# A change to a kernel

A Trainium2 kernel in raw Bass. Each change is traced through the code before it is run; then its result is given, and at the end why.

## The inputs

From the reference program:

~~~python
D_MODEL = 1024
BATCH = 1
SEQ = 256
DEPTH = 1
D_MIX = D_MODEL
D_NSA = D_MIX // 2
D_CONV = D_MIX - D_NSA
HEAD_DIM = 64
N_HEADS = D_NSA // HEAD_DIM
N_KV = 2
REP = N_HEADS // N_KV
KV_W = N_KV * HEAD_DIM
N_GATES = 3 * N_HEADS
D_IN = D_NSA + 6 * KV_W + N_GATES + 3 * D_CONV
L_CMP = 32
S_CMP = 16
L_SLC = 64
N_SEL = 16
WINDOW = 512
Q_BLOCK = 128
CMP_HIDDEN = 256
CONV_W = 3
D_FF = 2816
N_BUCKETS = 32
MAX_DIST = 128
RMS_EPS = 1e-6
NEG = -1e30
FORCE_BONUS = 1e4
N_META = 16
CONV_CH = 512
CONV_KERNEL = 31
RWKV_WIDTH = 512
RWKV_HEAD = 64
RWKV_HEADS = RWKV_WIDTH // RWKV_HEAD
RANK_W = 64
RANK_A = 64
RANK_G = 128
N_BRANCH = 2
SHIFT_TOTAL = 3 * RWKV_WIDTH + RANK_W + RANK_A + RANK_G
IN_SPLITS = [CONV_CH, 2 * CONV_CH, 2 * CONV_CH + SHIFT_TOTAL]
IN_TOTAL = 2 * CONV_CH + SHIFT_TOTAL + N_BRANCH * D_MODEL
RWKV_SPLITS = [RWKV_WIDTH, 2 * RWKV_WIDTH, 3 * RWKV_WIDTH, 3 * RWKV_WIDTH + RANK_W, 3 * RWKV_WIDTH + RANK_W + RANK_A]
PEER_HEADS = 8
PEER_NKEYS = 128
def setup_inputs(seed=0):
    out = dict(first_inputs(seed))
    for name, value in second_inputs(seed + 1).items():
        if name != "x":
            out[name + "_2"] = value
    return out
def setup_inputs(seed=0):
    import zlib
    import numpy as np
    out = dict(_drawn_inputs(seed))
    spreads = {}
    factors = {'g_mix_2': 6.993,
     'conv_b_2': 64.0,
     'conv_ln_g_2': 64.0,
     'conv_ln_b_2': 64.0,
     'w_up_2': 64.0,
     'a0_2': 4.683,
     'a_up_2': 4.959,
     'k_k_2': 64.0,
     'k_a_2': 7.468,
     'gn_g_2': 64.0,
     'gn_b_2': 64.0,
     'g_ffn_2': 42.656,
     'g_final_2': 31.536,
     'conv_w_2': 3.877,
     'w_conv_out_2': 3.268,
     'w0_2': 6.573,
     'w_q_2': 5.719,
     'sub_keys_2': 5.628,
     'expert_u_2': 6.911,
     'expert_v_2': 5.537}
    for name, (base, spread) in spreads.items():
        noise = np.random.default_rng([zlib.crc32(name.encode()), seed]).standard_normal(out[name].shape)
        drawn = base * np.exp(spread * noise) if base else spread * noise
        out[name] = jnp.asarray(drawn.astype(out[name].dtype))
    for name, factor in factors.items():
        out[name] = (out[name] * factor).astype(out[name].dtype)
    return out
~~~

## The kernel

This version passes the check below. Parts that the changes do not touch are left out, as marked.

~~~python
import numpy as np
import concourse.bass as bass
import concourse.mybir as mybir
from contextlib import ExitStack
P = 128
D = 1024
KD = D // P
TX = 256
N_META = 16
T2 = TX + N_META
TW = KD * P
RING = 3
BODY = 6
# ... lines 14 to 31 left out
NE = 128
# ... lines 33 to 83 left out
def bass_transformer_pair(nc, x_t, meta_t, kept, first, second, rel, w1_in, w1_cmp, w1_out, w1_ffn,
                          w2_in, w2_mid, w2_out, w2_q, w2_sub, experts, g_row, out_t, bias_rows):
    with ExitStack() as ctx:
# ... lines 87 to 91 left out
        w_hi = sb("w_hi", [P, RING, TW], F32R)
        w_lo = sb("w_lo", [P, RING, TW], F32R)
        kept_sb = sb("kept_sb", [P, N_KEPT])
        hx = sb("hx", [P, KD, T2])
        x_hi = sb("x_hi", [P, KD, T2], F32R)
        x_lo = sb("x_lo", [P, KD, T2], F32R)
# ... lines 98 to 103 left out
        psum = ctx.enter_context(nc.psum_tensor("psum", [P, 8, 512], F32))
# ... lines 105 to 114 left out
        hx1 = hx[:, :, N_META:T2]
# ... lines 116 to 173 left out
        tiles_used = sem("tiles_used")
# ... lines 175 to 216 left out
        ffn_gelu = sem("ffn_gelu")
        ffn_taps = sem("ffn_taps")
        ffn_copied = sem("ffn_copied")
        out_stored = sem("out_stored")
        at[0] = 0
        z2 = room(22, T2 + 1)
        alpha = room(4, T2)
        beta = room(4, T2)
        kappa = room(4, T2)
        rho = room(4, T2)
        beta_end = room(4, T2)
        kappa_end = room(4, T2)
        bonus = room(4, T2)
        gmul = room(4, T2)
        glu = room(4, T2 + TAPS - 1)
        conv_y = room(4, T2)
        chunk_decay = room(4, NCH)
        tm = room(2, 4 * P)
        scratch0 = at[0]
        gram = [room(7, 4, P) for _ in range(2)]
        ycol = [room(4, P) for _ in range(2)]
        f_t = room(4, 8 * HD)
        g_c = room(4, 8 * HD)
        state = room(4, 3, HD)
        top1 = at[0]
        stay = tm[:, 0, 0:14]
        tm_kappa = carve(8 * (T2 + 1), 8, 2, HD)
        tm_beta = carve(8 * (T2 + 1) + 8 * P, 8, 2, HD)
        G_L, G_LT, G_MT, G_L2, G_L2T, G_QT, G_RT = range(7)
        G_L4, G_L4T, G_L8T = G_L, G_LT, G_MT
# ... lines 247 to 252 stand in the diff
        stack_gram = lambda a: gram[0][:, a, 0, :]
        stack_y = ycol[0][:, 0, :]
        stack_v = tm[:, 1, 0:HD]
        stack_o = tm[:, 0, 0:HD]
        stack_in = rms[:, 0:4 * HD].rearrange("p (n k) -> p n k", n=4)
        side = lambda x: slice(x * HD, (x + 1) * HD)
        by_pair = lambda v: v.rearrange("p (r n) -> p r n", r=4)
        values = lambda r: g_c.rearrange("p a (r n) -> p a r n", r=4)[:, :, r:r + 2, :]
        group = lambda tg: (tg * P, min(P, T2 - tg * P))
        at[0] = scratch0
        delta = room(14, T2)
        at[0] = scratch0
        logdec = room(4, T2)
        cum = room(4, T2)
        a_gate = room(4, T2)
        kk = room(4, T2)
        k_new = room(4, T2)
        b_vec = room(4, T2)
        e_cum = room(4, T2)
        e_prev = room(4, T2)
        e_neg = room(4, T2)
        e_end = room(4, T2)
        assert max(at[0], top1) <= NE * TX - N_SECOND
        sqf = sq[:, :, :].rearrange("p a b -> p (a b)")
        sq4 = sqf[:, 0:4 * T2].rearrange("p (a b) -> p a b", a=4)
        e_t = sqf[:, 0:4 * P].rearrange("p (a b) -> p a b", a=4)
        o_in = sqf[:, 4 * P:8 * P].rearrange("p (a b) -> p a b", a=4)
        o_all = sqf[:, 8 * P:8 * P + 4 * T2].rearrange("p (a b) -> p a b", a=4)
        at[0] = scratch0
        gn_d = room(4, T2)
# ... lines 283 to 285 left out
        gate_z = z2[:, 0:16, 1:TX + 1]
# ... lines 287 to 308 left out
        GT = 15
# ... lines 310 to 375 left out
        f_ready = sem("f_ready")
# ... lines 377 to 391 left out
        gate_sig = sem("gate_sig")
# ... lines 393 to 414 left out
        def by_head(bank):
            return bank.rearrange("p (h t) -> p h t", h=4)
# ... lines 417 to 423 left out
        B_IN2, B_MID, B_OUT2, B_Q, B_EXP = base[3:]
# ... lines 425 to 427 left out
        def split_high(act, n, i=None, per=BODY):
            act.wait_ge(tile_landed[n % RING], trip(16 * (n // RING + 1), i, 16 * per // RING))
            if n >= RING:
                act.wait_ge(tiles_used, trip(n - RING + 1, i, per))
            act.activation(w_hi[:, n % RING, :], ring[:, n % RING, :], ACT.Copy).then_inc(high_ready, 1)
# ... lines 433 to 437 left out
        def split_low(eng, n, i=None, slots=(0, 1), per=BODY):
            if n % RING in slots:
                eng.wait_ge(high_ready, trip(n + 1, i, per))
                eng.tensor_tensor(w_lo[:, n % RING, :], ring[:, n % RING, :], w_hi[:, n % RING, :].bitcast(F32),
                                  ALU.subtract).then_inc(low_ready2 if n % RING == 2 else low_ready, 1)
        def tile_split(pe, n, i=None, per=BODY):
            low_wait(pe, n, i, per)
            return n % RING
        X_NORM0, X_MIX, X_NORM2, X_NORM4, X_BRANCH, X_MERGED, X_RAW5, X_NORM5 = range(8)
        B_V = B_EXP + NE
        branch_in = lambda q: conv_y[:, 2 * q:2 * q + 2, N_META:T2] if q < 2 else mid[:, 2 * q - 4:2 * q - 2, :]
# ... lines 449 to 458 left out
        def _(sp):
            sp.dma_start(hx1, x_t).then_inc(x_loaded, 16)
            sp.dma_start(hx[:, :, 0:N_META], meta_t).then_inc(meta_loaded, 16)
# ... lines 462 to 499 left out
        def _(pool):
# ... lines 501 to 508 left out
            def pool_splits(n0, n1):
                n0 += (2 - n0) % RING
                count = (n1 - n0 + RING - 1) // RING
                trips = count // 2
                if trips > 1:
                    with pool.Fori(0, trips) as i:
                        for k in range(2):
                            split_low(pool, n0 + RING * k, i, (2,))
                for k in range(2 * trips if trips > 1 else 0, count):
                    split_low(pool, n0 + RING * k, None, (2,))
# ... lines 519 to 526 left out
            pool_splits(B_IN2 + 17, B_MID + 10)
# ... lines 528 to 538 left out
            pool_splits(B_MID + 10, B_EXP + 2)
# ... lines 540 to 542 left out
            FILLED = [(a, min(1024, SCORE0 - a)) for a in range(E0 * TX, SCORE0, 1024)]
# ... lines 544 to 546 left out
            n0 = 2 + 3 * len(FILLED)
            pool_splits(B_EXP + n0, B_EXP + 62)
# ... lines 549 to 556 left out
        def _(pe):
            def norm_pe(n, width, bank):
                for k in range(KD):
                    pe.wait_ge(norm_squares, KD * n + k + 1)
                    mm = pe.matmul(psum[:, bank, 0:width], const("ones"), sq[:, k, 0:width],
                                   start=(k == 0), stop=(k == KD - 1))
                mm.then_inc(norm_sums, 1)
            def project(slot, dst, width, chunks=range(KD), t0=0, first=None):
                n = 0
                for k in chunks:
                    if first is not None:
                        pe.wait_ge(x_split, 4 * first + k // 2 + 1)
                    for w, x in ((w_hi, x_hi), (w_hi, x_lo), (w_lo, x_hi)):
                        mm = pe.matmul(dst, w[:, slot, k * P:(k + 1) * P], x[:, k, t0:t0 + width],
# ... lines 571 to 576 left out
            def down(slot, par):
                for m in range(KD):
                    for w, h in ((w_hi, h_hi), (w_hi, h_lo), (w_lo, h_hi)):
                        mm = pe.matmul(psum[:, 4 + m // 2, (m % 2) * TX:(m % 2 + 1) * TX], w[:, slot, m * P:(m + 1) * P],
# ... lines 581 to 589 left out
            def in1(k, i=None):
                slot = tile_split(pe, B_IN1 + k, i)
                pe.wait_ge((in1_even, in1_odd)[k % 2], trip(k // 2 + 1, i, 3))
                project(slot, psum[:, k % BODY, 0:TX], TX, first=None if k else X_NORM0).then_inc(tiles_used, 1)
# ... lines 594 to 684 left out
            def turn(gi, b, src, rows):
                bank = 5 + batches[0] % 2
                if batches[0] >= 2:
                    pe.wait_ge(turned_copied, batches[0] - 1)
                for i in range(REP):
                    mm = pe.transpose(psum[0:rows, bank, i * P:(i + 1) * P], src(i), const("ident"))
# ... lines 691 to 730 left out
            for m in range(KD):
                slot = tile_split(pe, B_OUT1 + m)
                if m >= 4:
                    pe.wait_ge(out1_ready, m - 3)
                project(slot, psum[:, m % 4, 0:TX], TX, first=None if m else X_MIX).then_inc(tiles_used, 1)
# ... lines 736 to 739 left out
            def ffn_up(j, k0, i=None):
                for half in range(2):
                    slot = tile_split(pe, B_FFN + k0 + half, i)
                    bank = 2 * (j % 2) + half
# ... lines 744 to 747 left out
                    project(slot, psum[:, bank, 0:TX], TX, first=X_NORM2 if j + half == 0 else None).then_inc(tiles_used, 1)
            def ffn_down(j, k0, i=None):
                slot = tile_split(pe, B_FFN + k0, i)
                pe.wait_ge(hidden_low, j + 1 if i is None else i * 2 + (j + 1))
                return down(slot, j % 2)
            ffn_up(0, 0)
            with pe.Fori(0, (NF - 2) // 2) as i:
                for s in range(2):
                    ffn_up(s + 1, 2 + 3 * s, i)
                    ffn_down(s, 4 + 3 * s, i).then_inc(tiles_used, 1)
            ffn_up(NF - 1, 3 * NF - 4)
            ffn_down(NF - 2, 3 * NF - 2).then_inc(tiles_used, 1)
            ffn_down(NF - 1, 3 * NF - 1).then_inc(tiles_used, 1)
            norm_pe(3, TX, 0)
            norm_pe(4, T2, 7)
            def in2(s):
                slot = tile_split(pe, B_IN2 + s)
# ... lines 765 to 768 left out
                project(slot, psum[:, s % 4, 0:T2], T2, first=X_NORM4 if s == 0 else None).then_inc(tiles_used, 1)
            def low_rank(n):
# ... lines 771 to 774 left out
                for m in range(4):
                    if n:
                        pe.wait_ge(up_ready, 4 * n - 3 + m)
                    pe.matmul(psum[:, 4 + m, 0:T2], colv(w, m * P, (m + 1) * P)[lo:hi], z2[lo:hi, src, 1:T2 + 1],
                              start=True, stop=True).then_inc(up_sum, 1)
            def head_sums(src, bank, done):
                for m in range(4):
                    mm = pe.matmul(psum[32 * m:32 * m + 32, bank, 0:T2], const("headones")[:, 0:P:4], src[:, m, :],
                                   start=True, stop=True)
                mm.then_inc(done, 1)
            def head_spread(src, bank, done):
                for m in range(4):
                    mm = pe.matmul(psum[:, bank + m, 0:T2], colv("headrows")[32 * m:32 * m + 32], src[32 * m:32 * m + 32],
                                   start=True, stop=True)
                mm.then_inc(done, 1)
            for s in range(22):
                in2(s)
                if 3 <= s < 6:
                    low_rank(s - 3)
                if s == 7:
                    pe.wait_ge(kk_squares, 1)
                    pe.wait_ge(up_ready, 12)
                    head_sums(sq4, 4, kk_sum)
                if s == 10:
                    pe.wait_ge(kk_formed, KK_INVERSE)
                    head_spread(rms[:], 4, kk_spread)
                if s == 12:
                    pe.wait_ge(bonus_in, 1)
                    pe.wait_ge(kk_formed, KK_UNIT)
                    for m in range(4):
                        mm = pe.matmul(psum[:, 4 + m, 0:T2], const("headones"), sq4[:, m, :], start=True, stop=True)
                    mm.then_inc(bonus_sum, 1)
            def output_gate(g, bank):
                slot = tile_split(pe, B_MID + g)
                project(slot, psum[:, bank, 0:TX], TX, t0=N_META).then_inc(tiles_used, 1)
# ... lines 810 to 815 stand in the diff
                    mm = pe.matmul(psum[:, 6 + r, 0:T2], const("ones"), (conv_y, sq4)[r][:, k, :], start=(k == 0), stop=(k == 3))
                mm.then_inc(cv_sum, 1)
            pe.wait_ge(in2_copied, 30)
            pe.wait_ge(up_ready, 12)
            pe.wait_ge(feats_ready, 2)
            def fm(x, h, t0, nt):
                q = slice(h % 2 * HD, (h % 2 + 1) * HD)
                return x[q, h // 2, t0:t0 + nt]
            def turn_in(tg, parts):
                t0, nt = group(tg)
                for part in parts:
                    n, m = part // 4, part % 4
                    if tg == 0 and n == 2:
                        pe.wait_ge(kappa_ready, 1)
                    src = (alpha, z2[:, 16:20, 1:T2 + 1], kappa_end, beta_end)[n]
                    mm = pe.transpose(psum[0:nt, FULL["turn"] + n, m * P:(m + 1) * P], src[:, m, t0:t0 + nt], const("ident"))
                    if m == 3:
                        mm.then_inc(tm_sum, 1)
            def grams(tg, hh, name, odd):
                t0, nt = group(tg)
                kinds = {"lt": ((beta, alpha), (kappa, alpha)), "l": ((alpha, beta),), "qr": ((beta, rho), (kappa, rho))}[name]
                for k, (x, y) in enumerate(kinds):
                    for h in (odd, odd + 2):
                        c = (2 * k + h // 2) * nt
                        mm = pe.matmul(psum[:, FULL[name][hh] + odd, c:c + nt], fm(x, 4 * hh + h, t0, nt),
                                       fm(y, 4 * hh + h, t0, nt), start=True, stop=True)
                return mm
            def product(tg, hh, name, a, rhs):
                nt = group(tg)[1]
                for h in range(4):
# ... lines 846 to 976 left out
            for tg in range(2):
# ... lines 978 to 982 left out
                    pe.wait_ge(kappa_ready, 2)
                    for name in ("lt", "l"):
                        for odd in range(2):
                            grams(tg, hh, name, odd).then_inc(gram_sum[hh], 1)
                for hh in range(2):
                    pe.wait_ge(gram_ready[0], 6 * tg + 2 + 2 * hh)
                    for odd in range(2):
                        grams(tg, hh, "qr", odd).then_inc(gram_sum[hh], 1)
                pe.wait_ge(gram_ready[0], 6 * tg + 4)
                pe.wait_ge(gram_ready[1], 6 * tg + 4)
                first_products(tg, 0)
                pe.wait_ge(gram_ready[0], 6 * tg + 6)
                first_products(tg, 1)
                pe.wait_ge(gram_ready[1], 6 * tg + 6)
                apply_power(tg, 0, 0)
                second_products(tg, 0)
                apply_power(tg, 1, 0)
                apply_power(tg, 0, 1)
                second_products(tg, 1)
                third_product(tg, 0)
                apply_power(tg, 1, 1)
                apply_power(tg, 0, 2)
                third_product(tg, 1)
                apply_power(tg, 1, 2)
                apply_power(tg, 0, 3)
                apply_power(tg, 1, 3)
                effects(tg, 0)
                effects(tg, 1)
                carry_keys(tg, 0)
                carry_keys(tg, 1).then_inc(f_sum, 1)
# ... lines 1013 to 1025 stand in the diff
                        stack_turn()
# ... lines 1027 to 1032 stand in the diff
                        stack_second()
                    elif c == 4:
                        stack_apply(1)
                        stack_third()
                    elif c == 5:
                        stack_apply(2)
                    elif c == 6:
                        stack_apply(3)
                    elif c == 7:
                        stack_effects()
            pe.wait_ge(eo_ready[0], 6)
            pe.wait_ge(o_ready, 2)
            recur(2, 0).then_inc(out_sum, 1)
            def group_sum():
                for m in range(4):
                    mm = pe.matmul(psum[:, m, 0:T2], const("headones"), o_all[:, m, :], start=True, stop=True)
                mm.then_inc(gn_sum, 1)
            pe.wait_ge(o_ready, 3)
            group_sum()
# ... lines 1052 to 1067 stand in the diff
                    pe.wait_ge(merged_ready, m - 3)
                slot = tile_split(pe, B_MID + 16 + m)
                b0 = 2 * (m % 4)
                project(slot, psum[:, b0, 0:TX], TX, range(4), first=None if m else X_BRANCH)
                project(slot, psum[:, b0 + 1, 0:TX], TX, range(4, 8), first=None if m else X_BRANCH).then_inc(tiles_used, 1)
            for m in range(KD):
                slot = tile_split(pe, B_OUT2 + m)
                project(slot, psum[:, m, 0:TX], TX, first=None if m else X_MERGED).then_inc(tiles_used, 1)
            for m in range(16):
                slot = tile_split(pe, B_Q + m)
                if m >= BODY:
                    pe.wait_ge(q_copied, m - BODY + 1)
                project(slot, psum[:, m % BODY, 0:TX], TX, first=None if m else X_RAW5).then_inc(tiles_used, 1)
                if m == 1:
                    norm_pe(5, TX, 7)
            pe.wait_ge(keys_loaded, 16)
            for n in range(2):
                if n == 0:
                    pe.wait_ge(q_copied, 16)
                for qt in range(2):
                    if n == 1:
                        pe.wait_ge(score_copied, 2 * qt + 2)
                    for k in range(8):
                        mm = pe.matmul(psum[:, 4 * qt + k // 4, (k % 4) * P:(k % 4 + 1) * P],
                                       query[:, 8 * n + k, qt * P:(qt + 1) * P], sub_keys[:, n, k, :],
                                       start=True, stop=True)
                        if k % 4 == 3:
                            mm.then_inc(score_sum, 1)
            pe.wait_ge(score_copied, 8)
            def expert_up(e, i=None, per=BODY):
                slot = tile_split(pe, B_EXP + e, i, per)
                pe.wait_ge(expert_act, trip(e + 1, i, per))
                project(slot, psum[:, e % BODY, 0:TX], TX).then_inc(tiles_used, 1)
            pe.wait_ge(x_split, 4 * X_NORM5 + 4)
            def gated_up(e, i=None):
                slot = tile_split(pe, B_EXP + e, i, GT)
                pe.wait_ge(expert_act, trip(e + BODY - 1, i, GT))
                pe.wait_ge(fresh_used, trip(e - E0 + 1, i, GT))
                project(slot, up_bank(e), TX).then_inc(tiles_used, 1)
# ... lines 1107 to 1133 left out
            def half_down(slot, par, tt):
                for w, h in ((w_hi, h_hi), (w_lo, h_hi), (w_hi, h_lo)):
                    for half in range(2):
                        mm = pe.matmul(psum[:, 4 + 2 * tt + half, :], h[:, par, tt * P:(tt + 1) * P],
                                       w[:, slot, half * 512:(half + 1) * 512], start=False, stop=False,
                                       skip_group_check=True)
                return mm
            def expert_down(e, i=None, per=BODY):
                slot = tile_split(pe, B_V + e, i, per)
                pe.wait_ge(coef_low, trip(e + 1, i, per))
                half_down(slot, e % 2, 0)
                half_down(slot, e % 2, 1).then_inc(tiles_used, 1)
            pieces(B_V, NE - 2, pe, expert_down)
            expert_down(NE - 2)
            slot = tile_split(pe, B_V + NE - 1)
            pe.wait_ge(coef_low, NE)
            half_down(slot, (NE - 1) % 2, 0).then_inc(half_done, 1)
            half_down(slot, (NE - 1) % 2, 1).then_inc(half_done, 1)
        exp_turn = []
        @block.vector
        def _(dve):
# ... lines 1155 to 1159 left out
            def norm_scale(n, width, bank, total=D, eps=EPS):
                dve.wait_ge(norm_sums, n + 1)
                dve.tensor_scalar(rms[:, 0:width], psum[:, bank, 0:width], 1.0 / total, eps,
# ... lines 1163 to 1165 left out
            def norm_pre(n, src, width, bank, gain, done=norm_part):
                norm_scale(n, width, bank)
# ... lines 1168 to 1174 left out
            def low_x(s, src):
                for q in range(4):
# ... lines 1177 to 1179 left out
                    dve.tensor_tensor(x_lo[:, 2 * q:2 * q + 2, 0:w], x, x_hi[:, 2 * q:2 * q + 2, 0:w].bitcast(F32),
# ... lines 1181 to 1183 left out
            def norm_post(n, y, width, bank, gain):
                norm_scale(n, width, bank)
# ... lines 1186 to 1195 left out
            split_low(dve, 0)
            split_low(dve, 1)
# ... lines 1198 to 1200 left out
            def in1(k, i=None):
                split_low(dve, B_IN1 + k + 2, i)
                if k % 2 == 0:
                    dve.wait_ge(tiles_used, trip(B_IN1 + k + 1, i))
# ... lines 1205 to 1261 left out
            def unit_max(gi):
# ... lines 1263 to 1266 left out
                for b in range(2):
# ... lines 1268 to 1270 left out
                    bank = psum[:, 2 * b:2 * b + 2, :].rearrange("p a (c k) -> p (a c) k", c=2)
                    logits_max(b, zbuf[gi % 2][:, b, :, 0:nk], bias_t[:, heads, TX - nk:TX], bank[:, :, 0:nk], stats)
# ... lines 1273 to 1296 left out
            for m in range(KD):
                split_low(dve, B_OUT1 + m + 2)
# ... lines 1299 to 1303 left out
            def ffn_dve(j, i=None):
# ... lines 1305 to 1311 left out
                for half, done in ((0, ffn_conv_g), (1, ffn_conv_u)):
                    split_low(dve, B_FFN + (3 * j + 1 if j else 2) + half, i)
# ... lines 1314 to 1327 left out
                if j > 0:
                    split_low(dve, B_FFN + 3 * j + 3, i)
# ... lines 1330 to 1336 left out
            split_low(dve, B_FFN + 3 * NF + 1)
            dve.wait_ge(tiles_used, B_FFN + 3 * NF)
# ... lines 1339 to 1345 left out
            zs = z2[:, :, 1:T2 + 1]
# ... lines 1347 to 1365 left out
            def shift(s):
                row = IN2_ROWS[s]
                dve.wait_ge(in2_copied, s + 1)
                dve.scalar_tensor_tensor(out=z2[:, row, 2:T2 + 1], in0=psum[:, s % 4, 0:T2 - 1], scalar=colv("mu", row - 8, row - 7),
                                         in1=z2[:, row, 2:T2 + 1], op0=ALU.mult, op1=ALU.add).then_inc(shifted, 1)
            def low(s):
                split_low(dve, B_IN2 + s)
# ... lines 1373 to 1503 left out
                apart = stack_o.rearrange("p (m t) -> p m t", m=4) if tg == 2 else o_in
                dve.tensor_tensor(o_all[:, :, t0:t0 + nt], by_head(psum[:, 2, :])[:, :, 0:nt], apart[:, :, 0:nt],
                                  ALU.add).then_inc(o_ready, 1)
            for tg in range(2):
                for hh, name in ((0, "lt"), (0, "l"), (1, "lt"), (1, "l"), (0, "qr"), (1, "qr")):
                    for odd in range(2):
                        dve.wait_ge(gram_sum[hh], 6 * tg + {"lt": 1, "l": 3, "qr": 5}[name] + odd)
                        keep(tg, hh, name, odd)
                for _ in range((7, 6)[tg]):
                    conv_pair()
                for j in range(4):
                    for hh in range(2):
                        add_power(tg, hh, j)
                        conv_pair()
                for hh in range(2):
                    add_effects(tg, hh)
                dve.wait_ge(decay_diag, tg + 1)
                dve.wait_ge(f_sum, tg + 1)
                for hh in range(2):
                    for p in range(2):
                        ft = by_pair(f_t[:, 2 * hh + p])
                        c = (2 * hh + p) * P
                        dve.tensor_tensor(ft, psum[:, F_BANKS, c:c + P], ft, ALU.add).then_inc(f_ready, 1)
                for _ in range((3, 4)[tg]):
                    conv_pair()
                dve.wait_ge(g_sum, tg + 1)
                dve.tensor_copy(values(2), psum[:, 2:4, :].rearrange("p r (a n) -> p a r n", a=4)).then_inc(g_ready, 1)
                dve.wait_ge(g_ready, 2 * tg + 2)
                for c in range(8):
                    add_state(tg, c)
# ... lines 1534 to 1539 stand in the diff
                        stack_zero()
                    elif c == 1:
                        stack_keep()
                    elif 3 <= c < 7:
                        stack_add(c - 3)
                    elif c == 7:
                        stack_add_effects()
                add_out(tg)
            add_out(2)
            while taps_done[0] < 2 * TAPS:
                conv_pair()
            dve.wait_ge(conv_tap, 2 * TAPS)
            dve.sem_inc(conv2_ready, 1)
            dve.wait_ge(gn_sum, 1)
            dve.wait_ge(o_ready, 3)
            step(dve.scalar_tensor_tensor(out=gn_d, in0=psum[:, 0:4, 0:T2], scalar=-1.0 / HD, in1=o_all,
                                          op0=ALU.mult, op1=ALU.add))
            dve.tensor_tensor(gn_s, gn_d, gn_d, ALU.mult).then_inc(gn_formed, 1)
            dve.wait_ge(cv_sum, 1)
            dve.tensor_scalar(rms[:], psum[:, 6, 0:T2], 1.0 / 512, None, ALU.mult).then_inc(cv_formed, 1)
            dve.wait_ge(cv_formed, CV_MEAN)
            dve.tensor_tensor(conv_y, conv_y, rms[:].unsqueeze(1).to_broadcast([P, 4, T2]),
# ... lines 1562 to 1571 stand in the diff
            step(dve.tensor_tensor(gn_d, psum[:, 4:8, 0:T2], gn_d, ALU.mult))
            dve.wait_ge(cv_root, 1)
# ... lines 1574 to 1588 stand in the diff
            low_x(X_BRANCH, branch_in)
            for m in range(KD):
                split_low(dve, B_MID + 16 + m + 2)
# ... lines 1592 to 1598 stand in the diff
            for m in range(KD):
                split_low(dve, B_OUT2 + m + 2)
                dve.wait_ge(tiles_used, B_OUT2 + m + 1)
                dve.tensor_tensor(hx1[:, m, :], psum[:, m, 0:TX], hx1[:, m, :], ALU.add).then_inc(out2_added, 1)
            for k in range(KD):
                if k % 2 == 0:
                    dve.wait_ge(high_part, 4 * X_RAW5 + k // 2 + 1)
                ins = dve.scalar_tensor_tensor(out=x_lo[:, k, 0:TX], in0=hx1[:, k, :], scalar=colv("ffn2", k, k + 1),
                                               in1=x_hi[:, k, 0:TX].bitcast(F32), op0=ALU.mult, op1=ALU.subtract)
                if k % 2:
                    ins.then_inc(x_split, 1)
            split_low(dve, B_Q + 2)
            split_low(dve, B_Q + 3)
            norm_scale(5, TX, 7)
            for m in range(16):
                if 4 <= m + 2 < 18:
                    split_low(dve, B_Q + m + 2)
                if 2 <= m < 2 + KD:
                    k = m - 2
                    ins = dve.scalar_tensor_tensor(out=sq[:, k, 0:TX], in0=hx1[:, k, :], scalar=colv("ffn2", k, k + 1),
                                                   in1=rms[:, 0:TX], op0=ALU.mult, op1=ALU.mult)
                    if k % 2:
                        ins.then_inc(norm_part, 1)
                dve.wait_ge(tiles_used, B_Q + m + 1)
                dve.tensor_tensor(query[:, m, :], psum[:, m % BODY, 0:TX], rms[:, 0:TX], ALU.mult).then_inc(q_copied, 1)
            low_norm(X_NORM5, TX)
            dve.wait_ge(x_split, 4 * X_NORM5 + 4)
            TICK = 2100
            turn = [2]
            def tile_between():
                if (B_EXP + turn[0]) % RING == 2:
                    turn[0] += 1
                split_low(dve, B_EXP + turn[0])
# ... lines 1632 to 1693 left out
            for k in range(turn[0], E0 + 1):
                split_low(dve, B_EXP + k)
# ... lines 1696 to 1729 left out
            def up_dve(k, b, i=None):
                e, q = E0 + b * GT + k, b * GQ + k
                split_low(dve, B_EXP + e + 2, i, per=GT)
# ... lines 1733 to 1744 left out
            split_low(dve, B_EXP + E0 + 1)
# ... lines 1746 to 1758 left out
            split_low(dve, B_V + 2)
            def second(k, i=None, per=BODY):
                low_coef(k + 2, i, per)
                split_low(dve, B_V + k + 3, i, per=per)
# ... lines 1763 to 1779 left out
        def _(act):
# ... lines 1781 to 1787 left out
            def high_x(s, src, ready=None):
                for q in range(4):
# ... lines 1790 to 1792 left out
                    act.activation(x_hi[:, 2 * q:2 * q + 2, 0:x.shape[2]], x, ACT.Copy).then_inc(high_part, 1)
# ... lines 1794 to 1796 left out
            split_high(act, 0)
            split_high(act, 1)
# ... lines 1799 to 1801 left out
            def in1(k, i=None):
                split_high(act, B_IN1 + k + 2, i)
                if k % 2:
                    act.wait_ge(tiles_used, trip(B_IN1 + k + 1, i))
# ... lines 1806 to 1813 left out
            for k in range(2 * BODY, Z1):
                in1(k)
                if k == 13:
                    act.wait_ge(gates_sum, 1)
                    act.activation(gates, psum[:, 6, 0:48].rearrange("p (a b) -> p a b", a=2), ACT.Sigmoid).then_inc(gates_ready, 1)
# ... lines 1819 to 1873 left out
            for m in range(KD):
                split_high(act, B_OUT1 + m + 2)
                act.wait_ge(tiles_used, B_OUT1 + m + 1)
# ... lines 1877 to 1882 left out
            def ffn_act(j, i=None):
# ... lines 1884 to 1887 left out
                for half in range(2):
                    split_high(act, B_FFN + (3 * j + 1 if j else 2) + half, i)
                    act.wait_ge(tiles_used, trips(BODY, B_FFN + (3 * j + half if j else half + 1)))
# ... lines 1891 to 1894 left out
                if j > 0:
                    split_high(act, B_FFN + 3 * j + 3, i)
# ... lines 1897 to 1903 left out
            split_high(act, B_FFN + 3 * NF + 1)
# ... lines 1905 to 1911 left out
            def low_rank_out(n):
                dst, b = ((logdec, "w0"), (a_gate, "a0"), (gmul, None))[n]
                for m in range(4):
                    act.wait_ge(up_sum, 4 * n + m + 1)
                    if n < 2:
                        act.activation(dst[:, m, :], psum[:, 4 + m, 0:T2], ACT.Sigmoid,
# ... lines 1918 to 1920 left out
            for s in range(22):
                row = IN2_ROWS[s]
                split_high(act, B_IN2 + s + 2)
                act.wait_ge(tiles_used, B_IN2 + s + 1)
                if s < N_SHIFT:
                    act.activation(z2[:, row, 1:T2 + 1], psum[:, s % 4, 0:T2], ACT.Copy,
                                   scale=stay[:, row - 8:row - 7]).then_inc(in2_copied, 1)
                else:
                    act.activation(z2[:, row, 1:T2 + 1], psum[:, s % 4, 0:T2], ACT.Copy).then_inc(in2_copied, 1)
                if s == 2:
                    act.wait_ge(shifted, 2)
                    act.activation(z2[0:HD, 20, 1:T2 + 1], z2[0:HD, 20, 1:T2 + 1], ACT.Tanh).then_inc(lowrank_ready, 1)
                    act.activation(z2[:, 21, 1:T2 + 1], z2[:, 21, 1:T2 + 1], ACT.Sigmoid).then_inc(lowrank_ready, 1)
                if 3 <= s < 6:
                    low_rank_out(s - 3)
                if s == 6:
                    act.wait_ge(kk_formed, KK_RAW)
                    act.activation(sq4, kk, ACT.Square).then_inc(kk_squares, 1)
                if s == 8:
                    act.wait_ge(kk_formed, KK_BOUND)
                    act.activation(rms[:], rms[:], ACT.Sqrt).then_inc(kk_root, 1)
                if s == 9:
                    act.wait_ge(cums_ready, 1)
                    act.activation(e_cum, cum, ACT.Exp).then_inc(cexp_ready, 1)
                    act.activation(e_neg, cum, ACT.Exp, scale=-1.0).then_inc(cexp_ready, 1)
                if s == 10:
                    act.activation(e_prev, e_prev, ACT.Exp).then_inc(cexp_ready, 1)
                    act.activation(e_end, e_end, ACT.Exp).then_inc(cexp_ready, 1)
                if s == 11:
                    act.activation(chunk_decay, cum[:, :, CH - 1:T2:CH], ACT.Exp).then_inc(cexp_ready, 1)
            act.wait_ge(in2_copied, 22)
            act.activation(z2[:, 4:8, 1:T2 + 1], z2[:, 4:8, 1:T2 + 1], ACT.Sigmoid).then_inc(glu_sig, 1)
            for g in range(8):
                split_high(act, B_MID + g + 2)
                act.wait_ge(tiles_used, B_MID + g + 1)
# ... lines 1956 to 1961 stand in the diff
                act.activation(gram[hh][0:nt, dst, :, 0:nt], by_head(psum[0:nt, FULL[name][hh], :]),
                               ACT.Copy).then_inc(pow_ready[hh], 1)
            def stack_power(name, k, dst):
                act.wait_ge(pow_sum[0], 12 + k)
                act.activation(stack_gram(dst), psum[:, LAST[name], 0:P], ACT.Copy).then_inc(pow_ready[0], 1)
            act.wait_ge(feats_ready, 2)
            act.wait_ge(kappa_ready, 2)
            for n, src in enumerate((alpha, z2[:, 16:20, 1:T2 + 1], beta, kappa)):
                act.activation(stack_in[:, n, :].rearrange("p (m t) -> p m t", m=4), src[:, :, 2 * P:T2], ACT.Copy).then_inc(stack_packed, 1)
            for tg in range(2):
                b0 = FULL["turn"]
                heads = lambda v: v.rearrange("p (h k) -> p h k", k=HD)
                for n in range(2):
                    act.wait_ge(tm_sum, 4 * tg + n + 1)
                    act.activation(tm[:, n, :], psum[:, b0 + n, :], ACT.Copy).then_inc(tm_ready, 1)
                for n, dst in ((2, tm_kappa), (3, tm_beta)):
                    act.wait_ge(tm_sum, 4 * tg + n + 1)
                    for s in range(2):
                        act.activation(dst[:, :, s, :], heads(psum[:, b0 + n, :]), ACT.Copy,
                                       scale=const("halves")[:, s:s + 1]).then_inc(tm_ready, 1)
                act.wait_ge(tm_ready, 6 * tg + 2)
                for hh in range(2):
                    act.activation(ycol[hh][:, :, 0:HD], heads(tm[:, 0, 4 * hh * HD:4 * (hh + 1) * HD]),
                                   ACT.Copy).then_inc(pow_ready[hh], 1)
                for hh in range(2):
                    act.wait_ge(pow_sum[hh], 6 * tg + 1)
                    act.activation(ycol[hh][:, :, HD:P], by_head(psum[:, FULL["mv"][hh], :])[:, :, 0:HD],
                                   ACT.Copy).then_inc(pow_ready[hh], 1)
                    copy_power(tg, hh, "l2", 2, G_L2)
                    copy_power(tg, hh, "l2t", 3, G_L2T)
                for hh in range(2):
                    copy_power(tg, hh, "l4", 4, G_L4)
                    copy_power(tg, hh, "l4t", 5, G_L4T)
                for hh in range(2):
# ... lines 1996 to 2001 stand in the diff
            act.wait_ge(pow_sum[0], 13)
            act.activation(stack_y[:, HD:P], psum[:, LAST["mv"], 0:HD], ACT.Copy).then_inc(pow_ready[0], 1)
            stack_power("l2", 2, G_L2)
            stack_power("l2t", 3, G_L2T)
# ... lines 2006 to 2024 stand in the diff
                               bias=colv("ln_b", m, m + 1)).then_inc(cv_out, 1)
            act.wait_ge(cv_out, 4)
            act.wait_ge(mid_ready, 1)
            high_x(X_BRANCH, branch_in)
            for m in range(KD):
                split_high(act, B_MID + 16 + m + 2)
            act.wait_ge(tiles_used, B_MID + 3 * KD)
            high_x(X_MERGED, lambda q: merged[:, 2 * q:2 * q + 2, :], lambda q: act.wait_ge(merged_ready, 2 * q + 2))
            def square(q):
                act.wait_ge(out2_added, 2 * q + 2)
                act.activation(sq[:, 2 * q:2 * q + 2, 0:TX], hx1[:, 2 * q:2 * q + 2], ACT.Square).then_inc(norm_squares, 2)
            for m in range(KD):
                split_high(act, B_OUT2 + m + 2)
                if m % 2 and m > 1:
                    square(m // 2 - 1)
            act.wait_ge(tiles_used, B_OUT2 + KD)
            for k in range(KD):
                act.wait_ge(out2_added, k + 1)
                ins = act.activation(x_hi[:, k, 0:TX], hx1[:, k, :], ACT.Copy, scale=colv("ffn2", k, k + 1))
                if k % 2:
                    ins.then_inc(high_part, 1)
            square(3)
            for m in range(16):
                split_high(act, B_Q + m + 2)
                if m == 1:
                    norm_root_act(5, TX)
            act.wait_ge(tiles_used, B_Q + 16)
            high_norm(X_NORM5, 3, TX)
            for n in range(2):
                for qt in range(2):
# ... lines 2055 to 2059 left out
            def expert(e, i=None):
                split_high(act, B_EXP + e + 2, i)
                act.wait_ge(tiles_used, trip(B_EXP + e + 1, i))
# ... lines 2063 to 2086 left out
            def up_act(k, b, i=None):
                e, q = E0 + b * GT + k, b * GQ + k
                split_high(act, B_EXP + e + 2, i, GT)
                weigh(q + 1, i)
                act.wait_ge(tiles_used, trip(B_EXP + e + 1, i, GT))
# ... lines 2092 to 2101 left out
            def high_coef(e, i=None, first=False):
                if not first:
                    act.wait_ge(tiles_used, trip(B_V + e - 1, i))
# ... lines 2105 to 2108 left out
            split_high(act, B_V + 2)
            def second(k, i=None):
                high_coef(k + 2, i)
                split_high(act, B_V + k + 3, i)
# ... lines 2113 to 2121 left out
def kernel(**inputs):
# ... lines 2123 to 2181 left out
    arrays = {
        "x_t": a["x"].reshape(TX, KD, P).transpose(2, 1, 0), "meta_t": g["meta_tokens_2"].reshape(N_META, KD, P).transpose(2, 1, 0),
# ... lines 2184 to 2195 left out
~~~

## The check

Each version is built for the chip and then run in the instruction-level simulator with its race detector on. The run must end, and the outputs must be finite and agree with the reference within bounds. A version can fail by a data race, a semaphore race, a deadlock, NaN or inf, wrong values, a read of memory that it has not written, or a refusal by the build. The simulator fills memory that was never written with NaN and refuses most reads of bytes that still belong to an earlier tile.

## Change 1, to the kernel above

~~~diff
--- before.py
+++ after.py
@@ -247,6 +247,8 @@
         FULL = {"turn": 4, "lt": (0, 4), "l": (2, 6), "qr": (0, 2), "mv": (6, 1), "l2": (4, 7), "l2t": (5, 0), "app0": (2, 3),
                 "l4": (4, 7), "l4t": (5, 0), "app1": (6, 1), "l8t": (2, 3), "app2": (4, 5), "app3": (6, 7),
                 "e": (0, 2), "o": (1, 3)}
+        HOLE_BANK = (7, 5)
+        gate_row = lambda g: 12 + g if g in (8, 9) else g
         F_BANKS, G_BANKS = slice(4, 8), slice(0, 4)
         LAST = {"turn": 6, "grams": 3, "mv": 4, "l2": 5, "l2t": 7, "app0": 6, "l4": 5, "l4t": 7, "app1": 4, "l8t": 3, "app2": 6,
                 "app3": 4, "e": 5, "o": 7}
@@ -810,6 +812,15 @@
             for g in range(8):
                 pe.wait_ge(in2_copied, 22 + g - 3)
                 output_gate(g, (22 + g) % 4)
+            def gate_part(g, bank, n0, n1):
+                slot = tile_split(pe, B_MID + g)
+                for n in range(n0, n1):
+                    k = n // 3
+                    w, x = ((w_hi, x_hi), (w_hi, x_lo), (w_lo, x_hi))[n % 3]
+                    mm = pe.matmul(psum[:, bank, 0:TX], w[:, slot, k * P:(k + 1) * P], x[:, k, N_META:T2],
+                                   start=(n == 0), stop=(n == 23))
+                if n1 == 24:
+                    mm.then_inc(tiles_used, 1)
             def conv_sum(r):
                 pe.wait_ge((conv2_ready, cv_squares)[r], 1)
                 for k in range(4):
@@ -1013,13 +1024,17 @@
                 for hh in range(2):
                     pe.wait_ge(eo_ready[hh], 2 * tg + 2)
                 carry_values(0)
+                pe.wait_ge(f_ready, 4 * tg + 4)
+                gate_part(8 + tg, HOLE_BANK[tg], 0, 12)
                 carry_values(1).then_inc(g_sum, 1)
-                pe.wait_ge(f_ready, 4 * tg + 4)
+                gate_part(8 + tg, HOLE_BANK[tg], 12, 24)
                 pe.wait_ge(g_ready, 2 * tg + 2)
                 for c in range(8):
                     mm = recur(tg, c)
                     if c == 7:
                         mm.then_inc(out_sum, 1)
+                    if tg == 0 and c == 6:
+                        pe.wait_ge(gate_sig, 1)
                     if tg == 0:
                         turn_in(1, (2 * c, 2 * c + 1))
                     elif c == 0:
@@ -1027,6 +1042,7 @@
                     elif c == 1:
                         stack_grams()
                     elif c == 2:
+                        pe.wait_ge(gate_sig, 2)
                         stack_first()
                     elif c == 3:
                         stack_apply(0)
@@ -1052,16 +1068,16 @@
             conv_sum(0)
             pe.wait_ge(gn_formed, GN_SQUARES)
             head_sums(gn_s, 4, gn_sum)
-            output_gate(8, 0)
-            output_gate(9, 1)
+            output_gate(10, 0)
+            output_gate(11, 1)
             conv_sum(1)
             pe.wait_ge(gn_formed, GN_INVERSE)
             pe.wait_ge(cv_formed, CV_VARIANCE)
             head_spread(gn_s[:, 0, :], 4, gn_spread)
-            for g in range(10, 16):
-                if g >= 12:
+            for g in range(12, 16):
+                if g >= 14:
                     pe.wait_ge(gate_sig, g - 11)
-                output_gate(g, g % 4)
+                output_gate(g, (g - 10) % 4)
             pe.wait_ge(gate_sig, 8)
             for m in range(KD):
                 if m >= 4:
@@ -1534,6 +1550,8 @@
                     if tg == 0 and c % 2 == 0 or tg == 0 and c == 7 or tg == 1 and c in (0, 2, 3, 4, 5, 6):
                         conv_pair()
                     if tg == 0:
+                        if c in (3, 5):
+                            split_low(dve, B_MID + 10 + (c - 3) // 2)
                         continue
                     if c == 0:
                         conv_pair()
@@ -1562,10 +1580,10 @@
                               ALU.subtract).then_inc(cv_formed, 1)
             dve.wait_ge(gn_sum, 2)
             dve.tensor_scalar(gn_s[:, 0, :], psum[:, 4, 0:T2], 1.0 / HD, GN_EPS, ALU.mult, ALU.add).then_inc(gn_formed, 1)
-            split_low(dve, B_MID + 10)
+            split_low(dve, B_MID + 12)
             dve.wait_ge(gn_root, 1)
             dve.reciprocal(gn_s[:, 0, :], gn_s[:, 0, :]).then_inc(gn_formed, 1)
-            split_low(dve, B_MID + 11)
+            split_low(dve, B_MID + 13)
             dve.wait_ge(cv_sum, 2)
             dve.tensor_scalar(rms[:], psum[:, 7, 0:T2], 1.0 / 512, LN_EPS, ALU.mult, ALU.add).then_inc(cv_formed, 1)
             dve.wait_ge(gn_spread, 1)
@@ -1574,15 +1592,13 @@
             step(dve.reciprocal(rms[:], rms[:]))
             dve.tensor_tensor(conv_y, conv_y, rms[:].unsqueeze(1).to_broadcast([P, 4, T2]),
                               ALU.mult).then_inc(cv_formed, 1)
-            split_low(dve, B_MID + 12)
-            split_low(dve, B_MID + 13)
+            split_low(dve, B_MID + 14)
             for m in range(4):
                 ins = dve.tensor_scalar(gn_d[:, m, :], gn_d[:, m, :], colv("gn_g", m, m + 1), colv("gn_b", m, m + 1),
                                         ALU.mult, ALU.add)
             step(ins)
-            split_low(dve, B_MID + 14)
+            split_low(dve, B_MID + 15)
             step(dve.tensor_tensor(gn_d, gn_d, bonus, ALU.add))
-            split_low(dve, B_MID + 15)
             dve.tensor_tensor(mid, gn_d[:, :, N_META:T2], gmul[:, :, N_META:T2], ALU.mult).then_inc(mid_ready, 1)
             split_low(dve, B_MID + 16)
             split_low(dve, B_MID + 17)
@@ -1592,7 +1608,7 @@
                 b0 = 2 * (m % 4)
                 dve.wait_ge(tiles_used, B_MID + 16 + m + 1)
                 dve.wait_ge(gate_sig, 8)
-                gates2 = z2[:, m:m + 9:8, 1:TX + 1]
+                gates2 = z2[:, m:gate_row(8 + m) + 1:gate_row(8 + m) - m, 1:TX + 1]
                 step(dve.tensor_tensor(part[:, m % 2], gates2, psum[:, b0:b0 + 2, 0:TX], ALU.mult))
                 dve.tensor_tensor(merged[:, m, :], part[:, m % 2, 0, :], part[:, m % 2, 1, :], ALU.add).then_inc(merged_ready, 1)
             low_x(X_MERGED, lambda q: merged[:, 2 * q:2 * q + 2, :])
@@ -1956,6 +1972,9 @@
                 if g == 0:
                     act.wait_ge(glu_ready, 1)
                 act.activation(gate_z[:, g, :], psum[:, (22 + g) % 4, 0:TX], ACT.Sigmoid).then_inc(in2_copied, 1)
+            def gate_out(g, bank):
+                act.wait_ge(tiles_used, B_MID + g + 1)
+                act.activation(z2[:, gate_row(g), 1:TX + 1], psum[:, bank, 0:TX], ACT.Sigmoid).then_inc(gate_sig, 1)
             def copy_power(tg, hh, name, k, dst):
                 nt = group(tg)[1]
                 act.wait_ge(pow_sum[hh], 6 * tg + k)
@@ -1996,6 +2015,12 @@
                     copy_power(tg, hh, "l8t", 6, G_L8T)
                 act.wait_ge(g_sum, tg + 1)
                 act.activation(values(0), psum[:, 0:2, :].rearrange("p r (a n) -> p a r n", a=4), ACT.Copy).then_inc(g_ready, 1)
+                gate_out(8 + tg, HOLE_BANK[tg])
+                if tg == 0:
+                    split_high(act, B_MID + 10)
+                    split_high(act, B_MID + 11)
+                else:
+                    split_high(act, B_MID + 12)
             act.wait_ge(tm_sum, 10)
             act.activation(stack_y[:, 0:HD], psum[:, LAST["turn"], 0:HD], ACT.Copy).then_inc(pow_ready[0], 1)
             act.activation(stack_v, psum[:, LAST["turn"], HD:P], ACT.Copy).then_inc(tm_ready, 1)
@@ -2006,19 +2031,17 @@
             stack_power("l4", 4, G_L4)
             stack_power("l4t", 5, G_L4T)
             stack_power("l8t", 6, G_L8T)
-            split_high(act, B_MID + 10)
             act.wait_ge(cv_formed, CV_DIFF)
             act.activation(sq4, conv_y, ACT.Square).then_inc(cv_squares, 1)
-            split_high(act, B_MID + 11)
+            split_high(act, B_MID + 13)
             act.wait_ge(gn_formed, GN_VARIANCE)
             act.activation(gn_s[:, 0, :], gn_s[:, 0, :], ACT.Sqrt).then_inc(gn_root, 1)
             act.wait_ge(cv_formed, CV_VARIANCE)
             act.activation(rms[:], rms[:], ACT.Sqrt).then_inc(cv_root, 1)
-            for g in range(8, 16):
-                if g >= 10:
+            for g in range(10, 16):
+                if g >= 12:
                     split_high(act, B_MID + g + 2)
-                act.wait_ge(tiles_used, B_MID + g + 1)
-                act.activation(gate_z[:, g, :], psum[:, g % 4, 0:TX], ACT.Sigmoid).then_inc(gate_sig, 1)
+                gate_out(g, (g - 10) % 4)
             act.wait_ge(cv_formed, CV_SCALED)
             for m in range(4):
                 act.activation(conv_y[:, m, :], conv_y[:, m, :], ACT.Silu, scale=colv("ln_g", m, m + 1),
~~~

### Trace

1. Hunks in order.
 - Names: `HOLE_BANK = (7, 5)`; `gate_row` maps 8→20 and 9→21, identity otherwise.
 - PE: `gate_part` does one gate's 24 matmuls in two pieces, with `tiles_used` at the end.
 - PE recurrence: the `f_ready` wait moves ahead of the first piece; gates 8 and 9 go around `carry_values(1)`; `gate_sig` waits are added at tg 0 c 6 and tg 1 c 2.
 - PE tail: gates 10 and 11, then 12..15, on banks (g-10)%4.
 - DVE: low splits of tiles 10 and 11 go to tg 0 c 3 and 5; the later ones shift; the `gates2` slice changes.
 - ACT: `gate_out`; high splits 10, 11 at tg 0 and 12 at tg 1; 13 before `gn_root`; the loop starts at g=10.

2. Rows of z2. `z2 = room(22, T2 + 1)` has rows 0..21, so 20 and 21 exist. `tm_kappa` starts at 8*273 with 1024 elements and `tm_beta` follows, ending at 2184+2048=4232, inside row 15. Rows 20 and 21 lie outside both. Is anything live there? Row 20 and 21 data are the low-rank inputs, read by `low_rank`. ACT waited on `up_sum` up to 12 in `low_rank_out`, and PE increments it on the reading matmuls. The shifts on those rows came before `act.wait_ge(shifted, 2)`. `turn_in` reads only rows 16:20. The old readers are ordered ahead of the new Sigmoid.

3. `gates2`: m=0 gives 0:21:20, rows 0 and 20. m=1 gives 1:22:20, rows 1 and 21. m=2 gives 2:11:8, rows 2 and 10. m=7 gives 7:16:8, rows 7 and 15. Every pair matches `gate_row`, and DVE waits for `gate_sig` 8, which counts all eight.

4. Bank 7 at tg 0, before the gate. `carry_keys` leaves sums in banks 4..7 (`F_BANKS`), and DVE reads all of them in four adds, each raising `f_ready`. `pe.wait_ge(f_ready, 4 * tg + 4)` is 4, now ahead of `gate_part(8, 7, 0, 12)`. `carry_values` produces banks 0..3, so it leaves the open group alone; `first_mm` clears only its own bank, by the Trainium skill's PSUM page. At n=0 start is set, and at n=23 stop; n=12 is k=4 with start False, so it accumulates.
 Could the earlier wait block? The DVE adds need `decay_diag` and `f_sum`, and stand before DVE's `g_sum` wait. ACT's `g_sum` wait is likewise not upstream. No cycle shows; the producer of `decay_diag` is left out.

5. Bank 7 at tg 0, after the gate. ACT runs `gate_out(8, 7)`: `tiles_used` ≥ B_MID+9, raised by the matmul n=23. PE meanwhile runs `turn_in(1, (2c, 2c+1))` on bank 4+part//4: c=0,1 bank 4; c=2,3 bank 5; c=4,5 bank 6; c=6 parts 12,13, bank 7. The wait `gate_sig` ≥ 1 stands at c==6 before `turn_in`. Closed. `recur` ran beside all four turn banks already, so it does not use 4..7.

6. Bank 5 at tg 1. The wait is `f_ready` ≥ 8. After the gate, c=0 is `stack_turn` (`LAST` 6), c=1 `stack_grams` (bank 3), c=2 `stack_first` (mv 4, l2 5, l2t 7). `gate_sig` ≥ 2 stands before `stack_first`, so bank 5 is read before its rewrite. The body of DVE's `stack_zero` is left out and is not guessed at.

7. Which engine splits which tile? `n0 = 2 + 3 * len(FILLED)` used as `B_EXP + n0` in `pool_splits` suggests B_EXP ≡ 0 mod 3. B_EXP = B_MID+24+8+16 then gives B_MID ≡ 0. Pool owns tiles 8, 11, 14; DVE owns 9, 10, 12, 13, 15. `split_low(dve, B_MID + 11)` is then a no-op. Tiles 8 and 9 are split high by the g<8 ACT loop (g+2 ≤ 9), and tile 8 low by `pool_splits(B_IN2 + 17, B_MID + 10)`. Both gates have weights in time.

8. High splits at tg 0. `split_high(10)` needs `tiles_used` ≥ B_MID+8; `split_high(11)` needs B_MID+9, met by gate 8. At tg 1 `split_high(12)` needs B_MID+10, gate 9. It overwrites slot 0, last read by tile 9, so it is ordered. DVE at tg 0 c 3 waits `high_ready` ≥ B_MID+11; ACT reaches it after `gate_out(8)`, which needs nothing from DVE past c 3, the `g_ready` copy being earlier. It closes. Overwriting w_lo of tile 7 is covered through the same `high_ready`.

9. The tail as a possible cycle. ACT's `split_high(13)` waits `tiles_used` ≥ B_MID+11, gate 10, and stands before `gn_root`. PE runs gate 10 after `head_sums(gn_s, 4, gn_sum)`, needing only GN_SQUARES from DVE and low 10, already made. DVE passes `gn_sum` 2, low 12 (high 12 done at tg 1), then waits `gn_root`. ACT gets past 13 once gate 10 is done. DVE low 13 follows. No cycle.
 PE gate 11 needs pool's low 11. Pool reaches `pool_splits(B_MID + 10, ...)` after lines left out; high 11 is now available earlier than before. Gate 11 now precedes `conv_sum(1)`, and the pool code before that split is unseen.

10. Later tail. PE gates 12 and 13 use lows 12 and 13 (banks 2, 3). ACT g=12: high 14 needs tile 11 used; g=13: high 15 needs tile 12; g=14: high 16 needs 13; g=15: high 17 needs 14. DVE lows 15, 16, 17 follow, and pool takes 14. The high sequence is 10, 11, …, 17 with no gap or repeat, so the cumulative counts hold. PE gate 14 on bank 0 waits `gate_sig` ≥ 3 (8, 9, 10 read); gate 15 on bank 1 waits 4. Right.

11. Banks for gates 10 and 11, namely 0 and 1: the group sums in 0..3 were read by DVE before GN_SQUARES, which PE awaited. Rows 10..15 are written after the recurrence, when PE's reads of `tm_kappa` and `tm_beta` are past: gate 10's `tiles_used` comes from a later matmul, and TensorE matmuls complete in program order by the skill's TensorE page.

12. DVE ordering at moved splits. `step(...)` still closes the gn_d add before `mid` is formed; the removed `split_low` carried only its own wait. Operands are legal: ACT reads fp32 PSUM and writes SBUF, and PE writes 256 fp32 columns in one bank.

13. Weighing. No fault follows from the printed lines. The riskiest new accesses are the holds of banks 7 and 5 under the recurrence, closed by `pe.wait_ge(gate_sig, 1)` at c 6 and `pe.wait_ge(gate_sig, 2)` before `stack_first`. Left open by unseen lines are `stack_zero`, any other carve on rows 20 and 21, and pool's order before tile 11. The forecast is a pass.

Verdict before the run: it passes the check (chance of passing: 80 in 100).

### Result

The version passed the check. It also gave the right result on a Trainium2 chip.

## Why change 1 passed

A near version deadlocked:

~~~text
DeadlockException: Deadlock detected!
simulate(): machine quiescent with 47 timeline(s) still parked — deadlock:
  core 0 I-11171: parked on SemWait { wait: SyncWait { sync_type: semaphore, id: 106, ant_name: Some("low_ready"), wait_mode: sem_ge_reg, wait_value: None, wait_reg: Some("SP_tmp_326") }, receive_overhead_ns: 0 }
  core 0 I-4103: parked on SemWait { wait: SyncWait { sync_type: semaphore, id: 226, ant_name: Some("cv_formed"), wait_mode: sem_ge_imm, wait_value: Some(3), wait_reg: None }, receive_overhead_ns: 29 }
~~~

From that version to this one:

~~~diff
--- before.py
+++ after.py
@@ -2034,4 +2034,5 @@
             act.wait_ge(cv_formed, CV_DIFF)
             act.activation(sq4, conv_y, ACT.Square).then_inc(cv_squares, 1)
+            split_high(act, B_MID + 13)
             act.wait_ge(gn_formed, GN_VARIANCE)
             act.activation(gn_s[:, 0, :], gn_s[:, 0, :], ACT.Sqrt).then_inc(gn_root, 1)
@@ -2039,5 +2040,5 @@
             act.activation(rms[:], rms[:], ACT.Sqrt).then_inc(cv_root, 1)
             for g in range(10, 16):
-                if g >= 11:
+                if g >= 12:
                     split_high(act, B_MID + g + 2)
                 gate_out(g, (g - 10) % 4)
~~~

The easiest place to break is the tail, where ACT's high split of tile 13 and DVE's low split of it sit in a chain of waits. DVE issues `split_low(dve, B_MID + 13)` and only afterwards writes `rms` with the increment that reaches CV_VARIANCE. If B_MID is a multiple of 3, as `n0 = 2 + 3 * len(FILLED)` suggests, tile 13 is in slot 1, so DVE waits for its `high_ready`.

This version has `split_high(act, B_MID + 13)` ahead of ACT's waits for GN_VARIANCE and CV_VARIANCE. It needs `tiles_used` of B_MID + 11, which gate 10 gives. Gate 10 waits for neither wait's result.

The near version makes that split at g = 11, after ACT's `act.wait_ge(cv_formed, CV_VARIANCE)`. DVE then waits for the high part of 13, and ACT waits for the increment behind DVE's low split. The message shows a wait on `cv_formed` of 3, which the increments (mean, difference, variance) make CV_VARIANCE. I-4103 is ACT's wait or PE's, which waits for the same value. The `low_ready` wait is likely a consumer farther on. The rule comes from the code: each queue runs its waits in order, so a split must not stand behind a result that its consumer produces only after its own wait for that split.

The trace in hindsight. The forecast was right. Step 9 decided it: it placed `split_high(13)` before `gn_root` and needed only gate 10 for it, though it did not name the `cv_formed` wait on which the near version stuck.

Step 9 is false in "needing only GN_SQUARES from DVE and low 10": `conv_sum(0)` stands before gate 10 and also waits for `conv2_ready` from DVE, which DVE raises earlier, so no cycle arises. Step 10 is false in "DVE lows 15, 16, 17 follow": by step 7's residues 17 is in slot 2, so that call does nothing on DVE and Pool splits it.

Step 7's residue was inferred. The simulator pass settles the doubts about `stack_zero`, rows 20 and 21 and Pool's order for that run.

To carry over. When weight splits are moved among the steps of a normalisation that two engines pass back and forth, check for each tile that the engine making its high part does so before it waits for anything that the low part's engine issues after its own split.
